# A change to a kernel

A Trainium2 kernel in raw Bass. Each change is traced through the code before it is run; then its result is given, and at the end why.

## The inputs

From the reference program:

~~~python
D_MODEL = 1024
BATCH = 1
SEQ = 256
DEPTH = 1
CTX_LEN = 256
GRID_W = 64
EPS = 1e-6
N_MOD = 6
GDN_HEADS = 8
GDN_HEAD_DIM = 128
GDN_WIDTH = GDN_HEADS * GDN_HEAD_DIM
GDN_CHUNK = 64
CONV_SIZE = 3
GLA_HEADS = 4
GLA_KEY_DIM = D_MODEL // 2
GLA_VALUE_DIM = D_MODEL
GLA_DK = GLA_KEY_DIM // GLA_HEADS
GLA_DV = GLA_VALUE_DIM // GLA_HEADS
GLA_GATE_RANK = 16
GLA_GATE_NORMALIZER = 16.0
GLA_CHUNK = 64
N_EXPERTS = 32
TOP_K = 4
D_EXPERT = D_MODEL
SWIGLU_LIMIT = 7.0
SWIGLU_ALPHA = 1.702
MOE_BLOCK = 128
IN_SPLITS = (GDN_WIDTH, GDN_WIDTH, GDN_WIDTH, GDN_WIDTH, 2 * GDN_HEADS, 2 * GDN_HEADS,
             GLA_KEY_DIM, GLA_KEY_DIM, GLA_VALUE_DIM, GLA_VALUE_DIM, 2 * GLA_GATE_RANK, 2 * D_MODEL)
D_IN = 4 * GDN_WIDTH + 4 * GDN_HEADS + 2 * GLA_KEY_DIM + 2 * GLA_VALUE_DIM + 2 * GLA_GATE_RANK + 2 * D_MODEL
F32 = jnp.float32
_first_inputs = first_inputs
_narrow_inputs = first_inputs
D_MIX = D_MODEL
N_HEADS_A = 8
HEAD_DIM_A = 64
Q_BLOCK = 128
N_HEADS_B = 8
def setup_inputs(seed=0):
    out = dict(first_inputs(seed))
    for name, value in second_inputs(seed + 1).items():
        if name != "x":
            out[name + "_2"] = value
    return out
def setup_inputs(seed=0):
    import zlib
    import numpy as np
    out = dict(_drawn_inputs(seed))
    spreads = {}
    factors = {'q_lat_norm_2': 4.714, 'conv_b_2': 6.953}
    for name, (base, spread) in spreads.items():
        noise = np.random.default_rng([zlib.crc32(name.encode()), seed]).standard_normal(out[name].shape)
        drawn = base * np.exp(spread * noise) if base else spread * noise
        out[name] = __import__('jax').numpy.asarray(drawn.astype(out[name].dtype))
    for name, factor in factors.items():
        out[name] = (out[name] * factor).astype(out[name].dtype)
    return out
~~~

## The kernel

This version passes the check below. Parts that the changes do not touch are left out, as marked.

~~~python
import math
from contextlib import ExitStack
import numpy as np
import concourse.bass as bass
from concourse import mybir
P = 128
D = 1024
KT = D // P
L = 256
NTILE = 2 * L // P
EPS = 1e-6
NMOD = 6
HA = 8
# ... lines 14 to 27 left out
HALF = 4
# ... lines 29 to 73 left out
class Filler:
    def __init__(self, s, A, S):
        self.A, self.S = A, S
# ... lines 77 to 80 left out
    def tokens(self, f):
        return slice(0, 2 * L) if f < NWHOLE else slice(L, 2 * L)
# ... lines 83 to 121 left out
def mix_in_stage(nc, A, C, S):
# ... lines 123 to 126 left out
    with Scope(nc, "mix_in_") as s:
# ... lines 128 to 155 left out
        s_cc, s_c, s_z, s_const, s_x, s_gb, s_w, s_w2 = (s.sem("cond_in"), s.sem("cond_silu"), s.sem("cond_zero"), s.sem("tables_in"),
# ... lines 157 to 181 left out
        def span(n):
            return slice(L, 2 * L) if latent(n) else slice(0, 2 * L)
# ... lines 184 to 190 left out
        with nc.Block() as block:
            @block.sync
            def _(sp):
# ... lines 194 to 220 left out
                sp.dma_start(S.g2, A.b_mod[:, 5 * D:6 * D].to_broadcast([P, D])).then_inc(s_gb, 16)
# ... lines 222 to 251 left out
            def _(act):
# ... lines 253 to 278 left out
                act.wait_ge(s_z, 1)
# ... lines 280 to 336 left out
                for c in (slice(0, HA), slice(HA, 2 * HA)):
# ... lines 338 to 455 left out
            def _(v):
                link = Chain(v, s_v)
                done = {"taps": 0}
                def convolve(n):
# ... lines 460 to 462 left out
                    for dr, dc in TAPS:
                        for j in range(2):
                            t = 2 * unit_at(n) + j
                            out = S.pq[:, t, :] if image_only else S.pkv[:, t - 8, :]
                            for image in ((True,) if image_only or dr else (True, False)):
                                cols = slice(L, 2 * L) if image else slice(0, L)
# ... lines 469 to 485 left out
                v.memset(ccolp[:], 0.0).then_inc(s_z, 1)
# ... lines 487 to 582 left out
def delta_scan_stage(nc, A, C, S):
# ... lines 584 to 586 left out
    d2, g2 = range(2), range(HA // HALF)
    heads = [slice(HALF * g, HALF * g + HALF) for g in g2]
    BATCH = [(d, g) for g in g2 for d in d2]
    PAIRS = (((0, 1), (2, 3)), ((3, 2), (1, 0)))
    FIRST = (slice(0, 64), slice(64, 128))
    SECOND = (slice(64, 128), slice(0, 64))
    LC = {(d, b): 32 * (b % 2) for d in d2 for b in range(NB)}
    TLB = ((0, 1, 2), (3, 2, 1))
    def quad(b):
        return slice(BLK * b, BLK * b + BLK)
# ... lines 597 to 599 left out
    USES += [("v", t, g) for t in range(NTILE) for g in g2]
    USES += [("kn", h) for h in range(HA)]
    USES += [("qn", b) for b in range(HA // 2)]
    for t in range(NTILE):
        USES += [(kind, t, g) for kind in (("kg", "qg") if t >= 2 else ("kg",)) for g in g2]
    USES += [("k", t, g) for t in range(NTILE) for g in g2]
# ... lines 606 to 618 left out
    with Scope(nc, "delta_scan_") as s:
# ... lines 620 to 652 left out
        s_x0, s_z = s.sem("x_start"), s.sem("tl_zeroed")
# ... lines 654 to 674 left out
        with nc.Block() as block:
            @block.sync
            def _(sp):
# ... lines 678 to 685 left out
                for f in range(F0, 12):
# ... lines 687 to 690 left out
                    if f == 5:
                        for g in g2:
# ... lines 693 to 724 left out
            def _(act):
# ... lines 726 to 736 left out
                for g in g2:
# ... lines 738 to 754 left out
                for t in range(NTILE):
                    for g in g2:
# ... lines 757 to 821 left out
            def _(v):
                for g in g2:
                    v.tensor_tensor(sq[:, heads[g]], k[:, heads[g]], k[:, heads[g]], ALU.mult).then_inc(s_sqk, 1)
                for t in range(NTILE):
                    for g in g2:
                        b = see(v, ("v", t, g))
                        v.tensor_copy(v_[:, heads[g], t * P:(t + 1) * P], b[:]).then_inc(freesem(("v", t, g)), 1)
                for g in g2:
                    v.wait_ge(s_rtk, g + 1)
                    v.tensor_tensor(k[:, heads[g]], k[:, heads[g]], sq[:, heads[g]], ALU.mult).then_inc(s_nk, 1)
                for t in range(NTILE):
# ... lines 833 to 837 left out
                    if t >= 2:
                        for g in g2:
# ... lines 840 to 843 left out
                    for g in g2:
# ... lines 845 to 855 left out
                m.then_inc(s_z, 1)
                v.wait_ge(s_bl, 32)
                v.wait_ge(s_x0, 2)
                for n in range(BLK - 1):
                    for d in d2:
                        j = n if d == 0 else BLK - 1 - n
                        c, i = (slice(0, j + 1), slice(j + 1, BLK)) if d == 0 else (slice(j, BLK), slice(0, j))
# ... lines 863 to 868 left out
                    for d in d2:
                        j = n if d == 0 else BLK - 1 - n
                        c, i = (slice(0, j + 1), slice(j + 1, BLK)) if d == 0 else (slice(j, BLK), slice(0, j))
# ... lines 872 to 925 left out
            def _(pe):
# ... lines 927 to 933 left out
                for t in range(NTILE):
                    for g in g2:
# ... lines 936 to 947 left out
                for t in range(NTILE):
                    for kind in (("kg", "qg") if t >= 2 else ("kg",)):
                        for g in g2:
# ... lines 951 to 962 left out
                for t in range(NTILE):
                    for g in g2:
# ... lines 965 to 967 left out
                pe.wait_ge(s_z, 1)
# ... lines 969 to 1053 left out
def linear_attention_stage(nc, A, C, S):
# ... lines 1055 to 1072 left out
    with Scope(nc, "linear_") as s:
# ... lines 1074 to 1102 left out
        s_z, s_w, s_ln, s_l, s_gt, s_gc, s_rest, s_gl = (s.sems(n, 2) for n in (
            "z_biased", "exp_abs", "softplus", "log_gate", "tile_sums", "chunk_sums", "exponent", "end_decay"))
        s_ex, s_m = s.sems("exped", 2), s.sems("scaled", 2)
# ... lines 1106 to 1124 left out
        with nc.Block() as block:
# ... lines 1126 to 1148 left out
            def _(pe):
# ... lines 1150 to 1172 left out
                for d in d2:
                    pe.wait_ge(s_m[d], 2)
# ... lines 1175 to 1192 left out
                for d in d2:
                    for c, (kk, qq) in enumerate(((ka[d], qa[d]), (kc[d], qc[d]))):
                        pe.wait_ge(s_m[d], 4 + 2 * c)
# ... lines 1196 to 1221 left out
            def _(act):
# ... lines 1223 to 1259 left out
                for d in d2:
                    act.wait_ge(s_rest[d], 1)
                    act.wait_ge(s_m[d], 1)
                    act.activation(z[d][:], w[d][:], ACT.Exp, scale=IG).then_inc(s_ex[d], 1)
                    copy_fill(F0 + 8 + d)
                for d in d2:
# ... lines 1266 to 1268 left out
                    act.wait_ge(s_m[d], 2)
# ... lines 1270 to 1273 left out
                for d in d2:
                    act.wait_ge(s_rest[d], 3)
                    act.wait_ge(s_m[d], 3)
                    exp_of(d, 0, gc[d][:], IG)
                    act.wait_ge(s_m[d], 4)
# ... lines 1279 to 1288 left out
            def _(v):
# ... lines 1290 to 1304 left out
                def times(d, dst, e, x, sc, n):
                    v.wait_ge(s_ex[d], n)
                    v.scalar_tensor_tensor(dst, e, sc, x, ALU.mult, ALU.mult).then_inc(s_m[d], 1)
# ... lines 1308 to 1340 left out
                lat = slice(L, 2 * L)
# ... lines 1342 to 1367 left out
def merge_route_stage(nc, A, C, S):
    with Scope(nc, "merge_") as s:
# ... lines 1370 to 1389 left out
        (s_in, s_pz, s_wo, s_x, s_sq, s_ss, s_v, s_rt, s_sil, s_ya, s_pa, s_t, s_y, s_z, s_xs, s_rs, s_tr, s_h, s_xt, s_xta, s_ln, s_sqb, s_pb) = (
# ... lines 1391 to 1394 left out
        s_rw, s_tab, s_wa, s_rb, s_br, s_l, s_e, s_p, s_r, s_m = (s.sem(n) for n in (
# ... lines 1396 to 1400 left out
        with nc.Block() as block:
# ... lines 1402 to 1450 left out
            def _(g):
                g.tensor_tensor(sq[:], S.oa[:], S.oa[:], ALU.mult).then_inc(s_sq, 1)
                for b in (S.wgt, S.mask, S.pos, S.posp):
                    g.memset(b[:], 0.0).then_inc(s_m, 1)
                g.wait_ge(s_pa, 2)
                g.memset(S.acc, 0.0)
            @block.scalar
            def _(act):
# ... lines 1459 to 1481 left out
                for t in range(2):
                    act.wait_ge(s_z, 2 * t + 2)
# ... lines 1484 to 1570 left out
            def _(v):
# ... lines 1572 to 1596 left out
                for b in range(4):
# ... lines 1598 to 1601 left out
                    c = slice(2 * b, 2 * b + 2)
# ... lines 1603 to 1605 left out
                def update(t, h):
                    c = slice(512 * h, 512 * h + 512)
# ... lines 1608 to 1610 left out
                    v.tensor_tensor(S.x[:, t, c], S.x[:, t, c], S.xn[:, t, c], ALU.add).then_inc(s_z, 1)
# ... lines 1612 to 1628 left out
                v.wait_ge(s_m, 4)
# ... lines 1630 to 1666 left out
def expert_stage(nc, A, C, S):
# ... lines 1668 to 1671 left out
    with Scope(nc, "expert_") as s:
# ... lines 1673 to 1705 left out
        with nc.Block() as block:
# ... lines 1707 to 1747 left out
            def _(v):
# ... lines 1749 to 1761 left out
                def add(it, q):
                    v.wait_ge(s_sc, it * 4 + (q + 1))
                    a = S.acc[:, q // 2, 512 * (q % 2):512 * (q % 2) + 512]
# ... lines 1765 to 1841 left out
            def _(pe):
                halves = (slice(0, SLOTS), slice(SLOTS, P))
# ... lines 1844 to 1853 left out
                def ups(it, odd):
                    pe.wait_ge(s_xT, it + 1)
                    pe.wait_ge(s_bs, it + 1)
                    for j in range(2):
                        x = slice(j * SLOTS, (j + 1) * SLOTS)
# ... lines 1859 to 1957 left out
def second_layer_stage(nc, A, C, S, out):
# ... lines 1959 to 1961 left out
    with Scope(nc, "attend_") as s:
        ring = Cut(S.ring[:].rearrange("p a n -> p (a n)"))
        wi = ring(3, KT, 512)
        proj = ring(2, IN2)
        bias = ring(H2, 2, L)
        first = ring.at
        qz, ka = ring(H2, L), ring(H2 // 2, L)
        wu = bias.rearrange("p h t n -> p (h t n)").rearrange("p (z k n) -> p z k n", z=2, k=KT)
        wd = ring.flat[:, first:first + 2 * D].rearrange("p (z n) -> p z n", z=2)
        late = Cut(wi.rearrange("p a k n -> p (a k n)"))
        wo, qb, kb = late(KT, D), late(H2, L)[0:HQ], late(H2, L)[0:HQ]
        last = Cut(wi.rearrange("p a k n -> p (a k n)"))
        last.at = KT * D
        cv, ge, ac, zo = last(2, 2, L), last(2, L), last(2, L), last(2, D)
        turned = Cut(S.work)
        hT, cT = turned(KT, L), turned(5, L)
        again = Cut(S.work)
        pr, prT = again(2, 2, L), again(2, 4, P)
        hT2, xn2 = again(KT, L), S.x
        wukv = Cut(S.ob[:].rearrange("p k n -> p (k n)"))(2, 2 * WA)
        y = Cut(S.ob[:].rearrange("p k n -> p (k n)"))(2, 2, WA)
        qc = Cut(S.fill.w[:].rearrange("p a k n -> p (a k n)"))(2, H2, HQ)
        part = Cut(S.fill.w[:].rearrange("p a k n -> p (a k n)"))(2, 2, 512)
        kc = Cut(S.xn[:].rearrange("p a n -> p (a n)"))(2, H2, HQ)
        yo = S.xn
        half = Cut(S.oa[:].rearrange("p k n -> p (k n)"))
        vb, gpost = half(2, H2, HD), half(D)
        gf = S.fill.o[:].rearrange("p a n -> p (a n)")
        sc = Cut(gf)(2, 2, L)
        yT = S.h2T
        late0 = Cut(S.late[:].rearrange("p a n -> p (a n)"))
        wuq, gpost2 = late0(3, H2 * HQ), late0(D)
        junk, gcol = s.sb("junk", [P, D]), s.sb("gcol", [P, 2 * KT + 5 + KT])
        gg, stat, rstd, warm = s.sb("gg", [P, KT]), s.sb("stat", [P, 18]), s.sb("rstd", [P, 16]), s.sb("warm", [P, 1])
        gcol2, taps = s.sb("gcol2", [P, KT]), s.sb("cw", [P, FT, 8])
        zero = s.sb("zero", [P, 512], BF16)
        rr = s.sb("rr", [P, 2])
        rope = s.sb("rope", [P, 2, 2, ROPE // 2])
        t1, t2 = s.sb("t1", [P, H2, ROPE // 2]), s.sb("t2", [P, H2, ROPE // 2])
        r1 = s.sb("r1", [P, 4, ROPE // 2])
        mx, rs = s.sb("mx", [P, 2, 2]), s.sb("rs", [P, 2, 2, H2])
        bank = [s.ps(f"bank{n}", [P, 4, P]) for n in range(8)]
        flat = lambda b: bank[b][:].rearrange("p a n -> p (a n)")
        pS = [bank[n][:].rearrange("p (r a) n -> p r (a n)", r=2) for n in range(2)]
        pT, pO, pY = [bank[2], bank[3]], [flat(n).rearrange("p (h n) -> p h n", n=HD) for n in (4, 5)], [bank[6], bank[7]]
        pu, py, pt = [bank[n][:].rearrange("p (r a) n -> p r (a n)", r=2) for n in (2, 3)], (0, 1, 6, 7), (4, 5)
        s_w = s.sems("w_in", 3)
        u_in, d_in = s.sems("up_in", 2), s.sems("down_in", 2)
        d_free = s.sems("down_used", 2)
        up, conv, gel, hidden = s.sems("up_done", 2), s.sems("conv_done", 2), s.sems("gelu_done", 2), s.sems("hid_done", 2)
        (s_g2, s_ze, s_x2, s_xr, s_xn, s_t2, s_l2, s_h2, s_k, s_yd, s_zs, s_zr, s_zd, s_out, s_ra) = (s.sem(n) for n in (
            "ffn_gains_in", "zeroed_sums", "x2_done", "x2_roots", "xn2_done", "x2_turned", "hT2_low", "hT2_high", "taps",
            "down_done", "out2_squares", "out2_roots", "out2_done", "stored", "root_chain"))
        (s_gc, s_gf, s_up, s_bias, s_wo, s_z, s_m, s_gg, s_t, s_ha, s_hd, s_p, s_c, s_sq, s_rt, s_n, s_xd, s_rr) = (s.sem(n) for n in (
            "gains_in", "final_gain_in", "up_in", "key_bias_in", "wo_in", "z_done", "scaled", "gains_joined", "z_turned", "hT_low",
            "hT_high", "projected", "copied", "squares", "roots", "norms", "x_done", "scale_done"))
        (s_lt, s_ct, s_u, s_qe, s_v, s_d, s_q, s_zq, s_qa, s_q2, s_qb, s_kb) = (s.sem(n) for n in (
            "latents_turned", "latents_copied", "up_done", "up_copied", "chain", "turned_by_angle", "q_turned", "zeroed",
            "q_copied", "latent_q_turned", "latent_q_copied", "latent_k_copied"))
        (s_s, s_b, s_ng, s_e, s_pt, s_pc, s_o, s_r, s_y, s_ys, s_yr, s_yt, s_tc, s_f, s_po, s_yo, s_os, s_or, s_on) = (
            s.sem(n) for n in (
                "scores", "biased", "negmax", "exped", "turned", "turned_copied", "o_done", "recip", "y_done", "y_squares",
                "y_roots", "y_turned", "y_copied", "first_part", "out_done", "joined", "out_squares", "out_roots",
                "out_norms"))
        STEPS = [(a, t, c) for a in range(2) for t in range(2) for c in range(H2 // 2)]
        with nc.Block() as block:
            @block.sync
            def _(sp):
                def block_in(v):
                    c, n = BLOCKS[v]
                    sp.dma_start(wi[:, v % 3, :, 0:n], A.w_in_2[:, c:c + n]
                                 .rearrange("(k p) n -> p k n", p=P)).then_inc(s_w[v % 3], 16)
                sp.dma_start(gcol[:], A.gains2_col).then_inc(s_gc, 16)
                block_in(0)
                sp.dma_start(gf, A.final_norm_g.to_broadcast([P, D])).then_inc(s_gf, 16)
                block_in(1)
                block_in(2)
                sp.dma_start(wuq, A.w_uq.rearrange("(k p) n -> p k n", p=P)).then_inc(s_up, 16)
                sp.dma_start(wukv, A.w_ukv.rearrange("(k p) n -> p k n", p=P)).then_inc(s_up, 16)
                sp.dma_start(rope[:], A.rope).then_inc(s_up, 16)
                sp.wait_ge(s_p, 2)
                block_in(3)
# ... lines 2044 to 2050 stand in the diff
                sp.dma_start(gcol2[:], A.norm_ffn_pre_col).then_inc(s_g2, 16)
                sp.dma_start(taps[:], A.conv_2_col).then_inc(s_g2, 16)
                sp.dma_start(gpost2, A.norm_ffn_post.to_broadcast([P, D])).then_inc(s_g2, 16)
                def up_in(z, u):
                    sp.dma_start(wu[:, z], A.w_up_units[bass.ds(u, 1)].rearrange("u p k n -> p (u k) n")).then_inc(u_in[z], 16)
                def down_in(z, r):
                    sp.dma_start(wd[:, z, :], A.w_down_2[bass.ds(r, P), :]).then_inc(d_in[z], 16)
                sp.wait_ge(s_e, 8)
                for z in range(2):
                    up_in(z, z)
                for z in range(2):
                    down_in(z, z * P)
                with sp.Fori(0, FT // 2 - 1) as i:
                    for z in range(2):
                        sp.wait_ge(up[z], i + 1)
                        up_in(z, i * 2 + (2 + z))
                        sp.wait_ge(d_free[z], i + 1)
                        down_in(z, i * (2 * P) + (2 + z) * P)
                for q in range(4):
                    t, c = q // 2, slice(512 * (q % 2), 512 * (q % 2) + 512)
                    sp.wait_ge(s_zd, q + 1)
                    sp.dma_start(out[0, t * P:(t + 1) * P, c], zo[:, t, c]).then_inc(s_out, 16)
                sp.wait_ge(s_out, 64)
            @block.gpsimd
            def _(g):
                g.memset(qz, 0.0).then_inc(s_zq, 1)
                g.memset(zero[:], 0.0).then_inc(s_ze, 1)
            @block.tensor
            def _(pe):
                def project(v, t):
                    c, n = BLOCKS[v]
                    g = 2 * v + t
                    pe.wait_ge(s_w[v % 3], 16 * (v // 3 + 1))
                    if v == 0:
                        pe.wait_ge(s_ha, t + 1)
                        pe.wait_ge(s_hd, t + 1)
                    if g >= 4:
                        pe.wait_ge(s_c, g - 3)
                    for k in range(KT):
                        m = pe.matmul(flat(4 + g % 4)[:, 0:n], hT[:, k, t * P:(t + 1) * P], wi[:, v % 3, k, 0:n],
                                      start=(k == 0), stop=(k == KT - 1))
                    m.then_inc(s_p, 1)
                def expand(t):
                    pe.wait_ge(s_up, 48)
                    pe.wait_ge(s_ct, 5)
                    if t:
                        pe.wait_ge(s_qe, 2)
                    for g in range(2):
                        for k in range(3):
                            m = pe.matmul(flat(g)[:, 0:4 * HQ], cT[:, k, t * P:(t + 1) * P],
                                          wuq[:, k, 4 * HQ * g:4 * HQ * (g + 1)], start=(k == 0), stop=(k == 2))
                    m.then_inc(s_u, 1)
                    for g in range(2):
                        for k in range(2):
                            m = pe.matmul(flat(2 + g), cT[:, 3 + k, t * P:(t + 1) * P],
# ... lines 2106 to 2113 stand in the diff
                for v in range(3):
                    for t in range(2):
                        project(v, t)
                pe.wait_ge(s_c, 4)
                for k in range(5):
                    for t in range(2):
                        m = pe.transpose(bank[k // 2][:, 2 * (k % 2) + t, :],
                                         proj[:, t, 3 * WA + k * P:3 * WA + (k + 1) * P], C.ident)
                    m.then_inc(s_lt, 1)
                for t in range(2):
                    project(3, t)
                expand(0)
                project(4, 0)
                expand(1)
                project(4, 1)
                pe.wait_ge(s_qe, 4)
                pe.wait_ge(s_c, 8)
                for t in range(2):
                    for x in range(2):
                        for c in range(4):
                            m = pe.transpose(bank[2 * t + x][:, c, :],
                                             proj[:, t, x * WA + c * P:x * WA + (c + 1) * P], C.ident)
                        m.then_inc(s_q, 1)
                pe.wait_ge(s_d, 2)
                pe.wait_ge(s_c, 10)
                for n in range(8):
                    x, t, g = n // 4, (n // 2) % 2, n % 2
                    if n == 4:
                        pe.wait_ge(s_qa, 4)
                    for h in range(4):
                        m = pe.transpose(bank[(n + 4) % 8][0:HQ, h, :], (qc, kc)[x][:, t, 4 * g + h, :], C.ident)
                    m.then_inc(s_q2, 1)
                def scores(n):
                    a, t, c = STEPS[n]
                    if n >= 2:
                        pe.wait_ge(s_e, n - 1)
                    for r in range(2):
                        h = 2 * c + r
                        if a == 0:
                            m = pe.matmul(pS[n % 2][:, r, :], qz[:, h, t * P:(t + 1) * P], ka[:, c, :],
                                          start=True, stop=True)
                        else:
                            m = pe.matmul(pS[n % 2][:, r, :], qb[:, h, t * P:(t + 1) * P], kb[:, h, :],
                                          start=True, stop=True)
                    m.then_inc(s_s, 1)
                def turn(n):
                    pe.wait_ge(s_e, n + 1)
                    if n >= 2:
                        pe.wait_ge(s_pc, n - 1)
                    for r in range(2):
                        for k in range(2):
                            m = pe.transpose(pT[n % 2][:, 2 * r + k, :], pr[:, n % 2, r, k * P:(k + 1) * P], C.ident)
                    m.then_inc(s_pt, 1)
                def values(n):
                    a, t, c = STEPS[n]
                    pe.wait_ge(s_pc, n + 1)
                    if c == 0 and n >= 8:
                        pe.wait_ge(s_y, n // 4 - 1)
                    for r in range(2):
                        h = 2 * c + r
                        for k in range(2):
                            val = proj[:, k, 2 * WA + h * HD:2 * WA + (h + 1) * HD] if a == 0 else vb[:, k, h, :]
                            m = pe.matmul(pO[(n // 4) % 2][:, h, :], prT[:, n % 2, 2 * r + k, :], val,
                                          start=(k == 0), stop=(k == 1))
                    m.then_inc(s_o, 1)
                def turn_out(a, t, b):
                    pe.wait_ge(s_y, 2 * a + t + 1)
                    for k in range(4):
                        m = pe.transpose(b[:, k, :], y[:, t, a, k * P:(k + 1) * P], C.ident)
                    m.then_inc(s_yt, 1)
                def multiply(a, t, h, b):
                    pe.wait_ge(s_tc, 2 * a + t + 1)
                    for k in range(4):
                        m = pe.matmul(b[:].rearrange("p a n -> p (a n)"), yT[:, 4 * a + k, t * P:(t + 1) * P],
                                      wo[:, 4 * a + k, 512 * h:512 * h + 512], start=(k == 0), stop=(k == 3))
                    m.then_inc(s_po, 1)
                pe.wait_ge(s_qb, 4)
                pe.wait_ge(s_kb, 4)
                for n in range(len(STEPS) + 2):
                    if n < len(STEPS):
# ... lines 2194 to 2204 left out
                turn_out(1, 1, pT[1])
                multiply(1, 0, 0, bank[4])
                multiply(1, 0, 1, bank[5])
                multiply(0, 1, 0, bank[6])
                multiply(0, 1, 1, bank[7])
                pe.wait_ge(s_tc, 4)
                multiply(1, 1, 0, bank[2])
                multiply(1, 1, 1, bank[3])
                pe.wait_ge(s_ze, 1)
                pe.wait_ge(s_f, 4)
                for b in py:
                    pe.matmul(flat(b), zero[:, 0:P], zero[:], start=True, stop=False)
                def turn_x(t):
                    pe.wait_ge(s_xn, t + 1)
                    pe.wait_ge(s_yo, 2)
                    if t:
                        pe.wait_ge(s_l2, 1)
                        pe.wait_ge(s_h2, 1)
                    for h in range(2):
                        for k in range(4):
                            m = pe.transpose(bank[pt[h]][:, k, :], xn2[:, t, (4 * h + k) * P:(4 * h + k + 1) * P], C.ident)
                        m.then_inc(s_t2, 1)
                def ups_half(z, t):
                    pe.wait_ge(u_in[z], 16)
                    pe.wait_ge(s_l2, t + 1)
                    pe.wait_ge(s_h2, t + 1)
                    pe.wait_ge(s_yo, 4)
                    for g in range(2):
                        for k in range(KT):
                            m = pe.matmul(pu[z][:, g, t * P:(t + 1) * P], wu[:, z, k, g * P:(g + 1) * P],
                                          hT2[:, k, t * P:(t + 1) * P], start=(k == 0), stop=(k == KT - 1))
                    return m
                def ups(z, landed):
                    pe.wait_ge(u_in[z], landed)
                    for g in range(2):
                        for k in range(KT):
                            m = pe.matmul(pu[z][:, g, :], wu[:, z, k, g * P:(g + 1) * P], hT2[:, k, :],
                                          start=(k == 0), stop=(k == KT - 1))
                    m.then_inc(up[z], 1)
                def downs(z, n, last=False):
                    pe.wait_ge(d_in[z], n * 16)
                    pe.wait_ge(hidden[z], n)
                    for t in range(2):
                        for h in range(2):
                            m = pe.matmul(flat(py[2 * t + h]), ac[:, z, t * P:(t + 1) * P], wd[:, z, 512 * h:512 * h + 512],
                                          start=False, stop=last, skip_group_check=not last)
                        if last:
                            m.then_inc(s_yd, 1)
                    if not last:
                        m.then_inc(d_free[z], 1)
                turn_x(0)
                ups_half(0, 0)
                ups_half(1, 0)
                turn_x(1)
                for z in range(2):
                    ups_half(z, 1).then_inc(up[z], 1)
                with pe.Fori(0, FT // 2 - 1) as i:
                    for z in range(2):
                        downs(z, i + 1)
                        ups(z, i * 16 + 32)
                downs(0, FT // 2)
                downs(1, FT // 2, True)
            def copy_turned(act, n):
                act.wait_ge(s_pt, n + 1)
                if n >= 2:
                    act.wait_ge(s_o, n - 1)
                act.activation(prT[:, n % 2], pT[n % 2][:], ACT.Copy).then_inc(s_pc, 1)
            @block.scalar
            def _(act):
                def square(src, c):
                    act.activation(junk[:, 0:src.shape[1]], src, ACT.Square, accum_out=stat[:, c:c + 1]).then_inc(s_sq, 1)
                def low(t):
                    act.wait_ge(s_t, 2 * t + 1)
                    for k in range(4):
                        m = act.activation(hT[:, k, t * P:(t + 1) * P], bank[2 * t][:, k, :], ACT.Copy, scale=gg[:, k:k + 1])
                    m.then_inc(s_ha, 1)
                def copy(v, t):
                    c, n = BLOCKS[v]
                    g = 2 * v + t
                    act.wait_ge(s_p, g + 1)
# ... lines 2285 to 2295 stand in the diff
                act.wait_ge(s_n, 2)
                act.activation(rstd[:, 0:2], stat[:, 0:2], ACT.Sqrt).then_inc(s_rt, 1)
                for t in range(2):
                    act.wait_ge(s_xd, t + 1)
                    act.wait_ge(s_sq, 2 + t)
                    square(X[:, t, :], 10 + t)
                act.wait_ge(s_n, 4)
                act.activation(rstd[:, 10:12], stat[:, 10:12], ACT.Sqrt).then_inc(s_rt, 1)
                act.wait_ge(s_rr, 1)
                for v in range(2):
                    for t in range(2):
                        copy(v, t)
                act.wait_ge(s_c, 4)
                for t in range(2):
                    act.wait_ge(s_sq, 4 + 2 * t)
                    square(proj[:, t, 3 * WA:3 * WA + QL], 2 + t)
                    act.wait_ge(s_sq, 5 + 2 * t)
                    square(proj[:, t, 3 * WA + QL:3 * WA + QL + KVL], 4 + t)
                for t in range(2):
                    copy(2, t)
                act.wait_ge(s_n, 6)
                act.activation(rstd[:, 2:6], stat[:, 2:6], ACT.Sqrt).then_inc(s_rt, 1)
                for v in range(3, 5):
                    for t in range(2):
                        copy(v, t)
                act.wait_ge(s_zq, 1)
                for t in range(2):
                    act.wait_ge(s_q, 2 * t + 1)
                    for c in range(4):
                        for r in range(2):
                            m = act.activation(qz[r * HD:(r + 1) * HD, 2 * c + r, t * P:(t + 1) * P],
                                               bank[2 * t][r * HD:(r + 1) * HD, c, :], ACT.Copy)
                    m.then_inc(s_qa, 1)
                    act.wait_ge(s_q, 2 * t + 2)
                    act.activation(ka[:, :, t * P:(t + 1) * P], bank[2 * t + 1][:], ACT.Copy).then_inc(s_qa, 1)
                for n in range(4, 8):
                    t, g = (n // 2) % 2, n % 2
                    act.wait_ge(s_q2, n + 1)
                    act.activation(kb[:, 4 * g:4 * g + 4, t * P:(t + 1) * P], bank[(n + 4) % 8][0:HQ, :, :],
                                   ACT.Copy).then_inc(s_kb, 1)
                def square_out(a, t):
                    act.wait_ge(s_y, 2 * a + t + 1)
                    act.wait_ge(s_ys, 2 * a + t + 1)
                    act.activation(junk[:, 0:WA], y[:, t, a, :], ACT.Square,
                                   accum_out=stat[:, 6 + 2 * t + a:7 + 2 * t + a]).then_inc(s_ys, 1)
                for n, (a, t, c) in enumerate(STEPS):
                    act.wait_ge(s_ng, n + 1)
                    if n >= 2:
                        act.wait_ge(s_pt, n - 1)
                    scale = 1.0 if a == 0 else HQ ** -0.5
                    src = sc[:, n % 2] if a == 0 else pS[n % 2]
                    for r in range(2):
                        m = act.activation(pr[:, n % 2, r, :], src[:, r, :], ACT.Exp, bias=mx[:, n % 2, r:r + 1],
                                           scale=scale, accum_out=rs[:, a, t, 2 * c + r:2 * c + r + 1])
                    m.then_inc(s_e, 1)
                    if n >= 1:
                        copy_turned(act, n - 1)
                    if n in (10, 14):
                        if n == 10:
                            act.wait_ge(s_sq, 8)
                            act.sem_inc(s_ys, 1)
                        square_out(0, n // 14)
                copy_turned(act, len(STEPS) - 1)
                for t in range(2):
                    square_out(1, t)
                act.wait_ge(s_ys, 5)
                act.activation(rstd[:, 6:10], stat[:, 6:10], ACT.Sqrt, scale=1.0 / WA, bias=C.eps[:]).then_inc(s_or, 1)
                act.wait_ge(s_yr, 1)
                def parted(t):
                    for h in range(2):
                        act.wait_ge(s_po, (1, 5)[t] + h)
                        act.activation(part[:, t, h, :], flat((0, 6)[t] + h), ACT.Copy,
                                       scale=rstd[:, 6 + 2 * t:7 + 2 * t]).then_inc(s_f, 1)
                def root_of(src, c, ready, n, sem):
                    act.wait_ge(*ready)
                    act.activation(junk[:], src, ACT.Square, accum_out=stat[:, c:c + 1]).then_inc(s_ys, 1)
                    act.wait_ge(s_ys, n)
                    act.activation(rstd[:, c:c + 1], stat[:, c:c + 1], ACT.Sqrt, scale=1.0 / D, bias=C.eps[:]).then_inc(sem, 1)
                def low_x(t):
                    act.wait_ge(s_g2, 48)
                    act.wait_ge(s_t2, 2 * t + 1)
                    for k in range(4):
                        m = act.activation(hT2[:, k, t * P:(t + 1) * P], bank[pt[0]][:, k, :], ACT.Copy, scale=gcol2[:, k:k + 1])
                    m.then_inc(s_l2, 1)
                parted(0)
                root_of(yo[:, 0, :], 10, (s_yo, 2), 6, s_or)
                parted(1)
                root_of(X[:, 0, :], 12, (s_x2, 1), 7, s_xr)
                low_x(0)
                root_of(yo[:, 1, :], 11, (s_yo, 4), 8, s_or)
                root_of(X[:, 1, :], 13, (s_x2, 2), 9, s_xr)
                low_x(1)
                with act.Fori(0, FT // 2) as i:
                    for z in range(2):
                        act.wait_ge(conv[z], i + 1)
                        act.activation(ge[:, z, :], cv[:, z, 0, :], ACT.Gelu_apprx_tanh).then_inc(gel[z], 1)
                act.activation(warm[:], C.eps[:], ACT.Sqrt)
                for t in range(2):
                    act.wait_ge(s_yd, t + 1)
                    for h in range(2):
                        q = 2 * t + h
                        if q:
                            act.wait_ge(s_zs, q)
                        act.activation(junk[:, 0:512], flat(py[q]), ACT.Square, scale=1.0 / 32,
                                       accum_out=stat[:, 14 + q:15 + q]).then_inc(s_zs, 1)
                    act.wait_ge(s_zr, 2 * t + 1)
                    act.activation(rstd[:, 14 + t:15 + t], stat[:, 14 + 2 * t:15 + 2 * t], ACT.Sqrt).then_inc(s_ra, 1)
            @block.vector
            def _(v):
                link = Chain(v, s_v)
                norm = Chain(v, s_n)
                def high(t):
                    v.wait_ge(s_t, 2 * t + 2)
                    for k in range(4, 8):
                        m = v.tensor_scalar(hT[:, k, t * P:(t + 1) * P], bank[2 * t + 1][:, k - 4, :], gg[:, k:k + 1], None,
# ... lines 2411 to 2419 stand in the diff
                v.wait_ge(s_gg, 1)
                high(0)
                high(1)
                v.wait_ge(s_sq, 2)
# ... lines 2424 to 2430 stand in the diff
                v.wait_ge(s_sq, 4)
                norm(v.tensor_scalar(stat[:, 10:12], stat[:, 10:12], 1.0 / D, EPS, ALU.mult, ALU.add))
                norm(v.reciprocal(stat[:, 10:12], stat[:, 10:12]))
                v.wait_ge(s_rt, 2)
                v.tensor_tensor(rr[:], rstd[:, 0:2], rstd[:, 10:12], ALU.mult).then_inc(s_rr, 1)
                v.wait_ge(s_sq, 8)
                v.tensor_scalar(stat[:, 2:4], stat[:, 2:4], 1.0 / QL, EPS, ALU.mult, ALU.add)
                norm(v.tensor_scalar(stat[:, 4:6], stat[:, 4:6], 1.0 / KVL, EPS, ALU.mult, ALU.add))
                norm(v.reciprocal(stat[:, 2:6], stat[:, 2:6]))
                for k in range(5):
                    v.wait_ge(s_lt, min(5, k // 2 * 2 + 2))
                    v.tensor_scalar(cT[:, k, :], flat(k // 2)[:, (k % 2) * L:(k % 2 + 1) * L],
                                    gcol[:, KT + k:KT + k + 1], None, ALU.mult).then_inc(s_ct, 1)
                v.wait_ge(s_rt, 3)
                for t in range(2):
                    cos, sin = rope[:, 0, t, :], rope[:, 1, t, :]
                    v.wait_ge(s_u, 2 * t + 1)
                    for g in range(2):
                        src = flat(g)[:, 0:4 * HQ].rearrange("p (h n) -> p h n", n=HQ)
                        m = v.tensor_scalar(qc[:, t, 4 * g:4 * g + 4, :], src, rstd[:, 2 + t:3 + t], None, ALU.mult)
                    m.then_inc(s_qe, 1)
                    v.wait_ge(s_u, 2 * t + 2)
                    for g in range(2):
                        src = flat(2 + g).rearrange("p (h n) -> p h n", n=NOPE + HD)
                        v.tensor_scalar(kc[:, t, 4 * g:4 * g + 4, 0:NOPE], src[:, :, 0:NOPE], rstd[:, 4 + t:5 + t], None,
                                        ALU.mult)
                        m = v.tensor_scalar(vb[:, t, 4 * g:4 * g + 4, :], src[:, :, NOPE:], rstd[:, 4 + t:5 + t], None,
                                            ALU.mult)
                    m.then_inc(s_qe, 1)
                    v.wait_ge(s_up, 48)
                    v.wait_ge(s_qe, 2 * t + 2)
                    def turn(dst, x1, x2, c, s_, a, b):
                        h = ROPE // 2
                        v.tensor_tensor(a, x2, s_, ALU.mult)
                        link(v.tensor_tensor(b, x1, s_, ALU.mult))
                        v.tensor_tensor(dst[..., 0:h], x1, c, ALU.mult)
                        link(v.tensor_tensor(dst[..., h:], x2, c, ALU.mult))
                        v.tensor_tensor(dst[..., 0:h], dst[..., 0:h], a, ALU.subtract)
                        link(v.tensor_tensor(dst[..., h:], dst[..., h:], b, ALU.add))
                    h = ROPE // 2
                    kr = proj[:, t, IN2 - ROPE:]
                    kd = r1[:, 2:4, :].rearrange("p a n -> p (a n)")
                    turn(kd, kr[:, 0:h], kr[:, h:], cos, sin, r1[:, 0, :], r1[:, 1, :])
                    link(v.tensor_copy(kc[:, t, :, NOPE:], wide(kd, H2)))
                    x1, x2 = qc[:, t, :, NOPE:NOPE + h], qc[:, t, :, NOPE + h:]
                    cw, sw = wide(cos, H2), wide(sin, H2)
                    v.tensor_tensor(t1[:], x2, sw, ALU.mult)
                    link(v.tensor_tensor(t2[:], x1, sw, ALU.mult))
                    v.tensor_tensor(x1, x1, cw, ALU.mult)
                    link(v.tensor_tensor(x2, x2, cw, ALU.mult))
                    v.tensor_tensor(x1, x1, t1[:], ALU.subtract)
                    v.tensor_tensor(x2, x2, t2[:], ALU.add).then_inc(s_d, 1)
                for n in range(4):
                    t, g = n // 2, n % 2
                    v.wait_ge(s_q2, n + 1)
                    v.tensor_copy(qb[:, 4 * g:4 * g + 4, t * P:(t + 1) * P], bank[n + 4][0:HQ, :, :]).then_inc(s_qb, 1)
                def take(g):
                    a, t = g // 2, g % 2
                    v.wait_ge(s_o, 4 * g + 4)
                    v.reciprocal(rs[:, a, t, :], rs[:, a, t, :]).then_inc(s_r, 1)
                    v.wait_ge(s_r, g + 1)
                    v.tensor_tensor(y[:, t, a, :].rearrange("p (h n) -> p h n", n=HD), pO[g % 2],
                                    deep(rs[:, a, t, :], HD), ALU.mult).then_inc(s_y, 1)
                def gain(a, t, b):
                    v.wait_ge(s_yt, 2 * a + t + 1)
                    for k in range(4):
                        kk = 4 * a + k
                        m = v.tensor_scalar(yT[:, kk, t * P:(t + 1) * P], b[:, k, :], gcol[:, KT + 5 + kk:KT + 6 + kk], None,
                                            ALU.mult)
                    m.then_inc(s_tc, 1)
                v.wait_ge(s_bias, 16)
                nb = 0
                for n, (a, t, c) in enumerate(STEPS):
                    v.wait_ge(s_s, n + 1)
                    if n >= 2:
                        v.wait_ge(s_e, n - 1)
                    if a == 0:
                        v.scalar_tensor_tensor(sc[:, n % 2], pS[n % 2], HD ** -0.5, bias[:, 2 * c:2 * c + 2, t, :],
                                               ALU.mult, ALU.add).then_inc(s_b, 1)
                        nb += 1
# ... lines 2511 to 2582 left out
                for t in range(2):
# ... lines 2584 to 2588 left out
                    for h in range(2):
                        q, c = 2 * t + h, slice(512 * h, 512 * h + 512)
# ... lines 2591 to 2595 left out
def build(nc, A, out):
    with Scope(nc) as s:
        C, S = Bag(), Bag()
# ... lines 2599 to 2601 left out
        S.a2, S.b2 = s.sb("a2", [P, KT]), s.sb("b2", [P, KT])
        S.g = s.sb("gates", [P, 2, D])
        S.g1, S.g2 = S.g[:, 0, :], S.g[:, 1, :]
        with Scope(nc) as mix:
# ... lines 2606 to 2627 left out
            S.acc = S.oa[:].rearrange("p (a b) n -> p a (b n)", a=2)
# ... lines 2629 to 2704 left out
    which = np.tile(np.eye(NE, dtype=np.float32), (3, 2))
# ... lines 2706 to 2734 left out
~~~

## The check

Each version is built for the chip and then run in the instruction-level simulator with its race detector on. The run must end, and the outputs must be finite and agree with the reference within bounds. A version can fail by a data race, a semaphore race, a deadlock, NaN or inf, wrong values, a read of memory that it has not written, or a refusal by the build. The simulator fills memory that was never written with NaN and refuses most reads of bytes that still belong to an earlier tile.

## Change 1, to the kernel above

~~~diff
--- before.py
+++ after.py
@@ -2044,7 +2044,7 @@
                 sp.dma_start(bias, A.key_bias).then_inc(s_bias, 16)
                 sp.wait_ge(s_p, 4)
                 block_in(4)
-                sp.wait_ge(s_z, 2)
+                sp.wait_ge(s_z, 4)
                 sp.dma_start(gpost, A.norm_mix_post.to_broadcast([P, D])).then_inc(s_wo, 16)
                 sp.wait_ge(s_p, 10)
                 sp.dma_start(wo, A.w_o.rearrange("(k p) n -> p k n", p=P)).then_inc(s_wo, 16)
@@ -2106,8 +2106,8 @@
                                           wukv[:, k, 512 * g:512 * (g + 1)], start=(k == 0), stop=(k == 1))
                     m.then_inc(s_u, 1)
                 for t in range(2):
-                    pe.wait_ge(s_z, t + 1)
                     for h in range(2):
+                        pe.wait_ge(s_z, 2 * t + h + 1)
                         for k in range(4):
                             m = pe.transpose(bank[2 * t + h][:, k, :], S.x[:, t, (4 * h + k) * P:(4 * h + k + 1) * P], C.ident)
                         m.then_inc(s_t, 1)
@@ -2285,11 +2285,11 @@
                     act.activation(proj[:, t, c:c + n], flat(4 + g % 4)[:, 0:n], ACT.Copy,
                                    scale=rr[:, t:t + 1]).then_inc(s_c, 1)
                 act.activation(warm[:], C.eps[:], ACT.Sqrt)
-                act.wait_ge(s_z, 1)
+                act.wait_ge(s_z, 2)
                 square(S.x[:, 0, :], 0)
                 act.wait_ge(s_gg, 1)
                 low(0)
-                act.wait_ge(s_z, 2)
+                act.wait_ge(s_z, 4)
                 act.wait_ge(s_sq, 1)
                 square(S.x[:, 1, :], 1)
                 low(1)
@@ -2411,9 +2411,11 @@
                                             ALU.mult)
                     m.then_inc(s_hd, 1)
                 for t in range(2):
-                    v.tensor_tensor(S.acc[:, t, :], S.acc[:, t, :], S.g2, ALU.mult).then_inc(s_m, 1)
-                    v.wait_ge(s_m, t + 1)
-                    v.tensor_tensor(S.x[:, t, :], S.x[:, t, :], S.acc[:, t, :], ALU.add).then_inc(s_z, 1)
+                    for h in range(2):
+                        c = slice(512 * h, 512 * h + 512)
+                        v.tensor_tensor(S.acc[:, t, c], S.acc[:, t, c], S.g2[:, c], ALU.mult).then_inc(s_m, 1)
+                        v.wait_ge(s_m, 2 * t + h + 1)
+                        v.tensor_tensor(S.x[:, t, c], S.x[:, t, c], S.acc[:, t, c], ALU.add).then_inc(s_z, 1)
                     if t == 0:
                         v.wait_ge(s_gc, 16)
                         v.tensor_tensor(gg[:], gcol[:, 0:KT], gcol[:, 2 * KT + 5:], ALU.mult).then_inc(s_gg, 1)
@@ -2424,7 +2426,7 @@
                 norm(v.tensor_scalar(stat[:, 0:2], stat[:, 0:2], 1.0 / D, EPS, ALU.mult, ALU.add))
                 norm(v.reciprocal(stat[:, 0:2], stat[:, 0:2]))
                 v.wait_ge(s_gf, 16)
-                v.wait_ge(s_z, 2)
+                v.wait_ge(s_z, 4)
                 v.wait_ge(s_rt, 1)
                 for t in range(2):
                     v.scalar_tensor_tensor(X[:, t, :], S.x[:, t, :], rstd[:, t:t + 1], gf, ALU.mult, ALU.mult).then_inc(s_xd, 1)
~~~

### Trace

**Step 1. The diff, in order.**
- Hunk 1 (sync): the wait before the `gpost` load goes from `s_z` 2 to 4. `gpost` is cut from `S.oa`.
- Hunk 2 (tensor): the wait moves inside `for h`, with count `2 * t + h + 1`. It touches `S.x`, banks 0 to 3 and `s_t`.
- Hunk 3 (scalar): the `s_z` waits go from 1 to 2 and from 2 to 4, before the two squares of `S.x`.
- Hunk 4 (vector): the multiply and add are split into column halves `c`. `s_m` and `s_z` now rise four times each. It touches `S.acc`, `S.x` and `S.g2`.
- Hunk 5 (vector): the `s_z` wait before `X` goes from 2 to 4.

**Step 2. The producer loop by hand.** The multiply writes `S.acc[:, t, c]` and increments `s_m`; `v.wait_ge(s_m, 2 * t + h + 1)` follows; then the add writes `S.x[:, t, c]` and increments `s_z`.
- t=0, h=0: columns 0 to 511, `s_m` becomes 1, wait 1, `s_z` becomes 1.
- t=0, h=1: columns 512 to 1023, `s_m` 2, wait 2, `s_z` 2. Then `gg` is written and `s_gg` rises.
- t=1, h=0: wait 3, `s_z` 3.
- t=1, h=1: wait 4, `s_z` 4.

The slices tile all 1024 columns of both tiles once. The Trainium skill's VectorE page warns that the DRAIN does not make a same-engine read-after-write safe without a semaphore. Does each add have one? Yes: its wait count equals the number of multiplies issued so far, so it can be met only after its own multiply.

**Step 3. Can a neighbouring vector instruction disturb a half in flight?** The multiply at h=1 may begin while the add at h=0 is still reading. It writes `S.acc[:, 0, 512:1024]`; the add reads `S.acc[:, 0, 0:512]` and writes `S.x[:, 0, 0:512]`. No byte is shared. At the tile boundary, t=1 touches other rows of `S.acc` and `S.x`. The `gg` multiply uses `gg` and `gcol` alone, after `s_gc` 16. No overlap appears.

**Step 4. Are the operands legal and shaped alike?** `S.acc` is `p a (b n)` with a=2, and the expert stage already slices it as `S.acc[:, q // 2, 512 * (q % 2):512 * (q % 2) + 512]`. `S.g2` is `S.g[:, 1, :]` of width D=1024, so `S.g2[:, c]` is [128, 512]. All three operands of each instruction are [128, 512] in SBUF and start at partition 0, so the quadrant hazard has no case here. The gate's load signals `s_gb` in the earlier mix-in stage; the waits on it are in omitted lines, and the diff reads the same bytes in the same stage. Names: the new `c` and `h` in the vector function are rebound by `for n, (a, t, c) in enumerate(STEPS)` and `h = ROPE // 2` before their next printed use. `high` uses only `t` and `k`, and the nested `turn` takes its own `c`.

**Step 5. The tensor waits.** Transpose column index is `(4 * h + k) * P`. For t=0, h=0 it covers 0 to 511 and waits for `s_z` 1, the add of exactly those columns. For t=0, h=1 it covers 512 to 1023 at 2. For t=1 the waits are 3 and 4. The increments sit on the adds themselves and come from one engine, VectorE, whose queue is strict FIFO per the Trainium skill's PSUM page, so value n names the n-th add. Could value 1 be reached by a different add? Only one engine increments `s_z` in the printed lines, and its adds run in order, so no.

**Step 6. What happens now that tensor may start half a tile earlier?** It writes bank 0 while vector adds columns 512 to 1023 of `S.x`: separate bytes. In PSUM, scalar's `low(t)` reads bank 2t after `s_t` 2t+1, and vector's `high(t)` reads bank 2t+1 after `s_t` 2t+2. Each `s_t` increment belongs to the last transpose into one bank, so tensor has moved to another bank when a reader begins. Banks 0 to 3 are each written once in this phase. The next user, the latent transposes into banks 0 to 2, follows `project(v, t)`, which waits on `s_ha` and `s_hd`; for t=1 both require 2, so all four banks have been read by then.

**Step 7. The scalar waits.** `square(S.x[:, 0, :], 0)` reads all 1024 columns. Its wait of 2 covers both adds of tile 0. `square(S.x[:, 1, :], 1)` needs adds 3 and 4, and waits 4. The second square reuses `junk` behind `s_sq` 1, which the diff keeps. An old count of 1 left here would have been a race on columns 512 to 1023; the diff changes it.

**Step 8. The `gpost` load.** `half` gives `vb` 2·8·64 = 1024 elements, then `gpost` the next 1024, which are the second half of `S.oa`, that is `S.acc[:, 1, :]`. Both adds of t=1 read those bytes. Is 4 enough? `s_z` reaches 4 only when the last add has completed, so no reader remains. `vb` covers `S.acc[:, 0, :]` and is written by vector only after `s_u`, which comes from `expand`, behind `s_ct` and the projections.

**Step 9. A cycle?** Vector issues all four pairs before waiting on anything from tensor; its only outside wait in the loop is `s_gc` 16, from sync's first load. Tensor's maximum wait is 4, and four increments exist. Scalar's `s_gg` follows `s_z` 2 on vector. Sync reaches its `s_z` 4 wait after `s_p` 4, which tensor reaches only after hT is complete, hence after all four adds. Nothing waits for a fifth increment.

**Step 10. Stale counts elsewhere.** Within the printed part of this stage every `s_z` wait, five in all, is rescaled, and the only `s_m` wait is the one in the loop. The `s_z` and `s_m` names in other stages are other scopes' semaphores. Lines 2194-2204 and 2511-2595 are partly left out and might use either name; by those points vector has already passed `s_z` 4, and tensor has transposed all of `S.x`, so a smaller count there would be met too late to matter.

**Step 11. The write to `X`.** Where `X` lives is left out. It is written after `s_z` 4, `s_rt` 1 (the root after both squares) and vector's own `high(1)`, which required `s_t` 4. So every earlier reader of `S.x` has finished even if the two share bytes.

**Step 12. Forecast.** No fault was found. Arithmetic per element is unchanged. The riskiest new access is tensor's read of `S.x[:, 0, 0:512]` while vector still works on the tile's other half; `pe.wait_ge(s_z, 2 * t + h + 1)`, matched to the half-column add, closes it. The version is expected to pass.

Verdict before the run: it passes the check (chance of passing: 96 in 100).

### Result

The version passed the check.

## Why change 1 passed

A near version failed with a data race:

~~~text
RaceCondition: Single-core race (core 0)
WRITE(x) without proper synchronization with prior op READ(x) which is Activation instruction #631, but this WRITE is only synchronized with Activation instructions through #629.
Prior Instruction I-9177 : ACT Activation wait:S[attend_z_done]>=1 out=[dt.float32@attend_junk_set:[[1024, 128], [1, 1024]], dt.float32@attend_stat_set:[[18, 128], [1, 1]]] in=[dt.float32@x_set:[[2048, 128], [1, 1024]], 0, 1, 0] func=ActivationFunctionType.Square  update:S[attend_squares]++1
[cut]
~~~

From that version to this one:

~~~diff
--- before.py
+++ after.py
@@ -2286,5 +2286,5 @@
                                    scale=rr[:, t:t + 1]).then_inc(s_c, 1)
                 act.activation(warm[:], C.eps[:], ACT.Sqrt)
-                act.wait_ge(s_z, 1)
+                act.wait_ge(s_z, 2)
                 square(S.x[:, 0, :], 0)
                 act.wait_ge(s_gg, 1)
~~~

The edit makes `s_z` count half tiles: each add on `S.x[:, t, c]` raises it, so tile 0 is complete at 2 and tile 1 at 4. The easiest place to break is a reader of a whole tile that keeps its old count. `square(S.x[:, 0, :], 0)` reads all 1024 columns, and `act.wait_ge(s_z, 2)` makes it follow both adds of tile 0.

The near version kept `act.wait_ge(s_z, 1)`. Value 1 comes from the add on columns 0 to 511, so the square could read columns 512 to 1023 while the second add still had to write them. Its message fits: the prior read is an ACT Square over 1024 elements of `x_set`, waiting for `S[attend_z_done]>=1`. The unsynchronised write to x is not named in the part of the message shown; it is likely the add for t=0, h=1, since nothing orders that add after the square.

The rule comes from the code: where each write raises the semaphore and a reader is ordered by that count alone, its wait must reach the increment of the last write among the bytes read. The other printed readers satisfy it: tensor uses `2 * t + h + 1`, matched to its half, and the second square and `X` wait for 4. The `gpost` load, which overwrites bytes of `S.acc` that the adds of t=1 read, also waits for 4.

On a chip. No chip run of this version is shown, and a pass in the simulator leaves that open.

The trace in hindsight. The forecast was right. Step 7 decided it: it matched the count 2 to both adds of tile 0 and foresaw that "An old count of 1 left here would have been a race on columns 512 to 1023", which the near version's message bears out. Step 5 closed the tensor reads and step 8 the `gpost` overwrite of `S.acc[:, 1, :]`; both hold on recount. Steps 4, 10 and 11 touched left-out lines (the waits on `s_gb`, further uses of `s_z` or `s_m`, the place of `X`); the pass shows no fault there in the simulator.

To carry over. When one engine's compute write is split into pieces that each raise a semaphore which only that engine increments, recompute every wait on it: there a reader of the whole tile needs the count of its last piece, a reader of one piece the count of that piece.
